# A change to a kernel

A Trainium2 kernel in raw Bass for eight cores. Each change is traced through the code before it is run; then its result is given, and at the end why.

## The inputs

From the reference program:

~~~python
D_MODEL = 1024
BATCH = 8
SEQ = 2048
DEPTH = 1
CHUNK = 128
A_GROUPS = 8
A_GROUP_DIM = D_MODEL // A_GROUPS
A_WIDTH = A_GROUPS * A_GROUP_DIM
B_HEADS = 16
B_HEAD_DIM = D_MODEL // B_HEADS
B_WIDTH = B_HEADS * B_HEAD_DIM
DILATED_PATTERNS = ((128, 1), (512, 4), (2048, 16))
N_BRANCHES = 2
D_FF = 4 * D_MODEL
EPS = 1e-6
IN_SPLITS = (A_WIDTH, 2 * A_WIDTH, 2 * A_WIDTH + B_WIDTH, 2 * A_WIDTH + 2 * B_WIDTH,
             2 * A_WIDTH + 3 * B_WIDTH, 2 * A_WIDTH + 3 * B_WIDTH + D_MODEL)
IN_COLS = 2 * A_WIDTH + 3 * B_WIDTH + N_BRANCHES * D_MODEL
kernel_name = "hybrid_gmlp_dilated_alibi_block"
def setup_inputs(seed: int = 0) -> dict:
    key = jax.random.key(seed)
    ks = jax.random.split(key, 20)
    f32 = jnp.float32
    def nrm(k, shape, scale):
        return jax.random.normal(k, shape, f32) * scale
    def gain(k, n):
        return 1.0 + nrm(k, (DEPTH, n), 0.02)
    return {
        "x": nrm(ks[0], (BATCH, SEQ, D_MODEL), 1.0),
        "norm_mix_pre": gain(ks[1], D_MODEL),
        "w_in": nrm(ks[2], (DEPTH, D_MODEL, IN_COLS), D_MODEL ** -0.5),
        "b_gate": nrm(ks[3], (DEPTH, N_BRANCHES, D_MODEL), 0.02),
        "ln_v_g": gain(ks[4], A_WIDTH),
        "ln_v_b": nrm(ks[5], (DEPTH, A_WIDTH), 0.02),
        "w_s": nrm(ks[6], (DEPTH, A_GROUPS, CHUNK, CHUNK), 0.5 * CHUNK ** -0.5),
        "b_s": 1.0 + nrm(ks[7], (DEPTH, A_GROUPS, CHUNK), 0.02),
        "w_a_proj": nrm(ks[8], (DEPTH, A_WIDTH, D_MODEL), A_WIDTH ** -0.5),
        "w_b_proj": nrm(ks[9], (DEPTH, B_WIDTH, D_MODEL), B_WIDTH ** -0.5),
        "w_out": nrm(ks[10], (DEPTH, D_MODEL, D_MODEL), D_MODEL ** -0.5),
        "norm_mix_post": gain(ks[11], D_MODEL),
        "norm_ffn_pre": gain(ks[12], D_MODEL),
        "w_ff1": nrm(ks[13], (DEPTH, D_MODEL, D_FF), D_MODEL ** -0.5),
        "w_ff2": nrm(ks[14], (DEPTH, D_FF, D_MODEL), D_FF ** -0.5),
        "norm_ffn_post": gain(ks[15], D_MODEL),
    }
~~~

## The kernel

This version passes the check below. Parts that the changes do not touch are left out, as marked.

~~~python
import math
from contextlib import ExitStack
import numpy as np
import ml_dtypes
import concourse.bass as bass
import concourse.mybir as mybir
from concourse.bass_utils import run_bass_kernel_spmd
F32 = mybir.dt.float32
BF16 = mybir.dt.bfloat16
AF = mybir.ActivationFunctionType
ALU = mybir.AluOpType
EPS = 1e-6
SEQ = 2048
DM = 1024
NCORES = 8
NHP = 8
K = 1024
class Stream:
    def __init__(self, e):
        self.e = e
        self.past = {}
    def wait_ge(self, sem, v):
        if v > self.past.get(id(sem), 0):
            self.e.wait_ge(sem, v)
            self.past[id(sem)] = v
FIRST = ("w6 g0 w16 t0 w4 t1 w4 t2 w4 t3 w6 k0 t4 q0 t5 w4 t6 v0 t7 v1 k1 t8 q1 t9 t10 v2 t11 v3 k2 t12 q2 t13 t14 v4 t15 v5 "
         "k3 q3 v6 v7").split()
# ... lines 28 to 34 stand in the diff
    PJ += [("v", _hp // 2 + 1, 4 * (_hp % 2) + _w) for _w in range(4)]
    for _w in range(4):
        PJ += [("k", _hp + 1, _w), ("q", _hp + 1, _w)]
for _w in range(4):
    PJ += [("k", 7, _w), ("q", 7, _w)]
NRAW = 7
PJ += [("r", n, hf) for n in range(NRAW) for hf in range(2)]
PJI = {t: i for i, t in enumerate(PJ)}
FBASE = [NFIRST + 12 * hp for hp in range(7)] + [NFIRST + 12 * 6 + 8]
# ... lines 44 to 50 stand in the diff
def fill_of(hp, k):
    a = FBASE[hp] + sum(FILL[hp][:k])
    return list(range(a, a + FILL[hp][k]))
def width(p, blocks):
    if p == 0:
        return 512 if blocks[1] < 15 else 384
    if p == 1:
        return 512 if blocks[1][1] < 3 else 384
    return 512
UORD = (0, 2, 1, 3, 4, 5, 6, 7)
UU = [(g, w) for g in UORD for w in range(4)]
UPE = ("u0 u1 u2 u3 a7 a8 u4 u5 u6 u7 u8 u9 u10 u11 a9 u12 a10 u13 B0 a11 u14 a12 u15 a13 a14 a15 u16 u17 u18 "
       "m0 m1 u19 m2 m3 u20 m4 m5 u21 m6 m7 u22 m8 m9 u23 m10 m11 u24 m12 m13 u25 m14 m15 u26 m16 m17 u27 m18 m19 u28 m20 m21 "
       "u29 m22 m23 u30 m24 m25 u31 m26 m27 p0.0 m28 m29 p0.1 m30 m31 p0.3").split()
UACT = ("u0 u1 a0 u2 a1 u3 a2 i0 a3 i1 a4 i2 u4 a5 u5 i3 u6 a6 u7 i4 u8 a7 u9 i5 u10 a8 u11 i6 a9 i7 u12 i8 a10 u13 i9 a11 i10 u14 a12 "
        "i11 u15 a13 i12 a14 i13 a15 i14 u16 u17 i15").split() + ["u%d" % k for k in range(18, 32)]
UDVE = ("S0 S1 W0 N0 S2 W1 N1 S3 N2 S4 N3 S5 N4 S6 N5 S7 N6 S8 N7 S9 N8 S10 N9 B0 S11 N10 X0 X1 S12 N11 X2 X3 S13 N12 X4 X5 S14 N13 X6 X7 "
        "S15 N14 N15").split()
UBANK = [(2, 3, 0, 1)[k % 4] for k in range(12)] + [0, 1, 0, 1] + [(4, 5, 0, 1, 2, 3)[k % 6] for k in range(16)]
def abank(n):
    return (6, 7) if n % 2 else (4, 5)
GPE = []
for _it in range(28):
    if _it == 0:
# ... lines 75 to 94 stand in the diff
    if i < 11:
        return ((4, 5), (0, 1), (6, 7))[(i - 4) % 3]
    return ((4, 5), (6, 7))[i % 2]
def tbank(i):
    return 3 if i <= 4 else 2 + i % 2
def rounds(g0):
    r = []
    for R in range(g0, 18):
        for g, j in ((R, 0), (R - 2, 5), (R - 1, 3), (R, 1), (R - 2, 6), (R - 1, 4), (R, 2)):
# ... lines 104 to 113 stand in the diff
def ring_slot(idx):
    return idx if idx < 4 else (0, 1, 2, 4, 3)[(idx - 4) % 5]
def ring_index(s, kind, n):
    return 30 * s + n if kind == 1 else 30 * s + 16 + n
def build_nc():
    nc = bass.Bass("TRN2", target_bir_lowering=False)
    def din(name, shape, dt=F32):
        return nc.dram_tensor(name, list(shape), dt, kind="ExternalInput").ap()
    x_d = din("x", [SEQ, DM])
    wqk_d = din("w_qk", [NHP, 128, 2048])
    wv_d = din("w_vb", [4, 128, 2048])
    wva_d = din("w_va", [4, 128, 2048])
    wu_d = din("w_u", [8, 128, 1024])
# ... lines 127 to 138 left out
    vscr_d = nc.dram_tensor("v_scr", [4, 4, 128, 4, 384], BF16).ap()
# ... lines 140 to 157 left out
    def ps(b):
        return psall[:, b, :]
# ... lines 160 to 180 left out
    wqk = [buf("wqk%d" % i, o * K, [8, 256]) for i, o in enumerate((144, 148, 60))]
# ... lines 182 to 198 left out
    wu = [buf("wu%d" % i, o * K, [8, 128]) for i, o in enumerate((132, 134, 140, 142, 128, 130, 136, 138))]
# ... lines 200 to 207 left out
    gv = [buf("gv%d" % i, o * K, [1024], F32) for i, o in enumerate((188, 192, 124))]
    hTc = [buf("hTc%d" % i, o * K, [8, 128]) for i, o in enumerate((64, 66, 68, 70, 92, 104, 160, 198, 200, 202))]
    tmpm = [buf("tmpm%d" % i, (204 + i) * K, [512]) for i in range(2)]
    raw = [buf("raw%d" % i, o * K, [1024], F32) for i, o in enumerate((112, 120, 128, 136, 88, 100, 72))]
# ... lines 212 to 218 left out
    xo = [buf("xo%d" % i, o * K, [1024], F32) for i, o in enumerate((176, 180, 144, 48, 52, 56, 60))]
    xslot = [0, 1, 2, 3, 4, 5, 6, 0, 1, 3, 4, 5, 6, 0, 1, 3]
    xn3 = [buf("xn3_%d" % i, o * K, [1024]) for i, o in enumerate((202, 44))]
# ... lines 222 to 224 left out
    junk5 = [buf("junk5%d" % i, o * K, [1024]) for i, o in enumerate((148, 36))]
    junk6 = [buf("junk6%d" % i, o * K, [1024]) for i, o in enumerate((150, 38))]
    tp = [buf("tp%d" % i, o * K, [1024], F32) for i, o in enumerate((40, 32))]
# ... lines 228 to 231 left out
    RO = [152, 160, 168, 192, 184]
    r1 = [buf("r1_%d" % i, o * K, [7, 4, 128]) for i, o in enumerate(RO)]
    r2 = [buf("r2_%d" % i, o * K, [8, 512]) for i, o in enumerate(RO)]
    sn = [buf("sn%d" % i, o * K, [512], F32) for i, o in enumerate((144, 146, 148, 150, 128, 130, 132, 134, 136, 138, 140, 142))]
# ... lines 236 to 239 left out
    XI = {}
# ... lines 241 to 245 left out
    XUSE = [(s, o, p) for s in range(2) for o in (5, 6) for p in range(4)]
    xi_nth = {u: sum(1 for v in XUSE[:i] if XI[v] == XI[u]) for i, u in enumerate(XUSE)}
# ... lines 248 to 260 left out
    d_x1, d_ra, d_rb = sems("d_x1", 7), sems("d_ra", 5), sems("d_rb", 5)
# ... lines 262 to 264 left out
    s_pj, s_pc, s_k0, s_k1, s_s, s_ex, s_mk, s_pt0, s_pt1, s_ln, s_rx, s_nm = [
        sem("s_" + n) for n in ("pj", "pc", "k0", "k1", "s", "ex", "mk", "pt0", "pt1", "ln", "rx", "nm")]
# ... lines 267 to 270 left out
    s_o, s_os, s_or, s_op, s_oa, s_oq, s_o2, s_on, s_ot, s_oc = [
        sem("s_" + n) for n in ("o", "os", "or", "op", "oa", "oq", "o2", "on", "ot", "oc")]
    s_f = sems("s_f", 7)
    s_sn1, s_sn2, s_sn3, s_re, s_e0, s_e1, s_e2, s_rl, s_hd, s_ts = [
        sem("s_" + n) for n in ("sn1", "sn2", "sn3", "re", "e0", "e1", "e2", "rl", "hd", "ts")]
    s_w2, s_sb, s_s1, s_ac, s_fs, s_ga, s_fr, s_fi = [sem("s_" + n) for n in ("w2", "sb", "s1", "ac", "fs", "ga", "fr", "fi")]
# ... lines 277 to 280 left out
    def conv_entry(i):
# ... lines 282 to 284 left out
        c = slice(2048 * h, 2048 * h + 2048)
        return w2b_d[q][:, c], w2_d[q][:, c]
    def tensor(e):
        s = Stream(e)
        def mm(out, l, r, start, stop):
            return e.matmul(out, lhsT=l, rhs=r, start=start, stop=stop, skip_group_check=True)
# ... lines 291 to 298 left out
        def transposes(bk, src):
            pbf = ps(bk).bitcast(BF16)
            for kc in range(8):
                t = e.transpose(out=pbf[:, 128 * kc:128 * kc + 128], in_=src[:, 128 * kc:128 * kc + 128], identity=ident[:])
            return t
        def project(G):
            kind, a, b = PJ[G]
            bk = (7, 6)[G % 2]
            s.wait_ge(s_gb, 2)
            s.wait_ge(s_pc, G - 1)
            if kind in "kq":
# ... lines 310 to 312 left out
                for kc in range(8):
                    m = mm(ps(bk), wqk_of(a)[:, kc, 128 * j:128 * j + 128], hT[:, kc, 512 * b:512 * b + 512], kc == 0, kc == 7)
            elif kind == "v":
                s.wait_ge(d_wv[a % 2], 16 * (a // 2 + 1))
                for u in range(2):
                    i = 2 * b + u
                    wait_tile(i)
                    for kc in range(8):
                        m = mm(ps(bk)[:, 256 * u:256 * u + 256], hT[:, kc, 128 * i:128 * i + 128], wvb[a % 2][:, kc, :], kc == 0 and u == 0, kc == 7)
            else:
                s.wait_ge(s_hc, a + 1)
                s.wait_ge(d_wva, 64)
                for kc in range(8):
                    m = mm(ps(bk), hTc[a][:, kc, :], wva[:, kc, 512 * b:512 * b + 512], kc == 0, kc == 7)
# ... lines 327 to 329 left out
        def scores(n):
# ... lines 331 to 338 left out
            for i, blk in enumerate(blocks):
                for hh in range(2):
                    rows = slice(64 * hh, 64 * hh + 64)
# ... lines 342 to 352 left out
                    t = mm(psall[:, sb + hh, n0:n0 + nn], kk, qq, i == 0, i == len(blocks) - 1)
            t.then_inc(s_s, 1)
        def pv(hp, c):
            idx, d, sd, hj = 4 * hp + c, hp % 2, (hp // 2) % 2, hp % 2
            s.wait_ge(s_nm, 2 * idx)
            s.wait_ge(d_v0[d], 64 * (hp // 2 + 1))
            s.wait_ge(d_v1[d], 16 * (hp // 2 + 1))
            def out(hh, m0, mn):
                return ps(4 + hh).rearrange("p (a m) -> p a m", a=4)[:, :, m0:m0 + mn]
            for j in range(8):
                s.wait_ge(s_mk, 20 * hp + j + 1)
                for i, blk in enumerate((2 * j, 2 * j + 1)):
                    w = 16 if blk < 15 else 8
                    for hh in range(2):
                        r = PT0[(8 * hp + j) % NP0][:, hh, 256 * i + 4 * w * c:256 * i + 4 * w * c + 4 * w]
                        m = mm(out(hh, 8 * blk, w), V0[d][:, blk, 64 * hh:64 * hh + 128], r.rearrange("p (a m) -> p a m", a=4),
                               blk == 0, False)
                if c == 3:
                    m.then_inc(s_pt0, 1)
            for n2 in range(2):
                s.wait_ge(s_mk, 20 * hp + 8 + 3 * c + n2 + 1)
                for i in range(2):
                    b = 2 * n2 + i
                    w = 64 if b < 3 else 32
                    for hh in range(2):
                        r = PT12[(3 * idx + n2) % NP12][:, hh, 256 * i:256 * i + 4 * w]
                        m = mm(out(hh, 32 * b, w), V1[d][:, 4 * c + b, 64 * hh:64 * hh + 128], r.rearrange("p (a m) -> p a m", a=4), False, False)
                m.then_inc(s_pt1, 1)
            s.wait_ge(s_mk, 20 * hp + 8 + 3 * c + 3)
            for a in range(4):
                for hh in range(2):
                    m = mm(ps(4 + hh)[:, 128 * a:128 * a + 128], stg[sd][:, 4 * c + a, hj, 64 * hh:64 * hh + 128],
                           PT12[(3 * idx + 2) % NP12][:, hh, 128 * a:128 * a + 128], False, a == 3)
            m.then_inc(s_pt1, 1)
        G = 0
        for t in FIRST:
            n = int(t[1:])
            if t[0] == "w":
                s.wait_ge(s_pi, 1)
                for _ in range(n):
                    mm(ps(2), warm[:, 0:128], warm[:], True, True)
            elif t[0] == "g":
                s.wait_ge(s_vi, 2)
                s.wait_ge(d_grow, 16)
                for hf in range(2):
                    mm(ps(6 + hf), ones1[0:1, :], grow[0:1, 512 * hf:512 * hf + 512], True, True).then_inc(s_gn, 1)
            elif t[0] == "t":
                s.wait_ge(d_c0, 32)
                s.wait_ge(s_xn, n + 1)
                if n >= 4:
                    wait_tile(n - 4)
                transposes((4, 5, 0, 1)[n % 4], xn[n % NXN]).then_inc(s_tr, 1)
            else:
                project(G)
                G += 1
        for hp in range(NHP):
            for k in range(10):
                scores(20 * hp + 2 * k)
                scores(20 * hp + 2 * k + 1)
                for G in fill_of(hp, k):
# ... lines 413 to 420 stand in the diff
        srcs = (hT, hT, yaT, ybT)
        rot = [(int(t[1:3]), int(t[4])) for t in GPE if t[0] == "p" and t[1:3] in ("28", "29", "30", "31")]
        def gate_done(it, j):
            s.wait_ge((s_th[0], s_th[1], s_m2, s_m3)[j], it + 1)
        def gate_product(it, j):
            cb, w = it // 4, it % 4
            if it < 28:
                bk = 4 * (it % 2) + j
                if it < 2:
                    used = [k for k in range(32) if UBANK[k] == bk]
                    if used:
                        s.wait_ge(s_ug, used[-1] + 1)
# ... lines 433 to 436 left out
            else:
                r = rot.index((it, j))
                bk = r % 3
                if r >= 3:
                    gate_done(*rot[r - 3])
                else:
                    gate_done(26, bk)
# ... lines 444 to 448 left out
            for kc in range(8):
                m = mm(ps(bk), wg[cb % 2][:, j, kc, :], srcs[j][:, kc, 512 * w:512 * w + 512], kc == 0, kc == 7)
            m.then_inc(s_gp[j], 1)
        for t in UPE:
            n = int(t[1:].split(".")[0])
            if t[0] == "p":
                gate_product(n, int(t[-1]))
            elif t[0] == "u":
                g, w = UU[n]
                bk = UBANK[n]
                before = [k for k in range(n) if UBANK[k] == bk]
                if before:
                    s.wait_ge(s_ug, before[-1] + 1)
                elif bk < 4:
# ... lines 463 to 465 left out
                if bk in (4, 5):
                    s.wait_ge(s_ge, 2 * 14 + 2)
                s.wait_ge(*((d_wu[g // 2], 32) if g < 4 else (d_wu[2], 64)))
                for kc in range(8):
                    m = mm(ps(bk), wu[g][:, kc, :], hT[:, kc, 512 * w:512 * w + 512], kc == 0, kc == 7)
                m.then_inc(s_u, 1)
            elif t[0] == "a":
# ... lines 473 to 478 left out
                for hf in range(2):
                    if n >= 9:
                        s.wait_ge(s_ge, 2 * (n - 2) + hf + 1)
                    for kc in range(8):
                        m = mm(ps(abank(n)[hf]), hc[:, kc, :], wva[:, kc, 512 * hf:512 * hf + 512], kc == 0, kc == 7)
                    m.then_inc(s_va, 1)
            elif t[0] == "B":
# ... lines 486 to 488 left out
                for hf in range(2):
                    mm(ps(2 + hf), onesf[:], wsTf[:, 512 * hf:512 * hf + 512], True, True).then_inc(s_gn, 1)
            else:
# ... lines 492 to 496 left out
                po = ps(6 + n % 2).rearrange("p (t b m) -> p t b m", t=16, b=4)
                for bi in range(4):
                    m = mm(po[:, :, bi, :], gc[:, (4 * n4 + bi + 6) % 16, 128 * g:128 * g + 128], wsT[:, g, :].rearrange("p (t m) -> p t m", t=16),
                           bi == 0, bi == 3)
                m.then_inc(s_gm, 1)
        def ffn1(n, j, ba, bb):
            h, g = n // 16, n % 16
            n1, n2 = slice(1024 * h, 1024 * h + 512), slice(1024 * h + 512, 1024 * h + 1024)
            idx = ring_index(h, 1, g)
            wt = r1[ring_slot(idx)]
            first = [i for i in range(idx + 1) if ring_slot(i) == ring_slot(idx)]
            s.wait_ge(d_ra[ring_slot(idx)], 16 * len(first))
            if j >= 2 and j != 5:
                s.wait_ge(d_rb[ring_slot(idx)], 16 * len([i for i in first if i % 30 < 16]))
            bk = (ba, bb, ba, bb, ba, ba, bb)[j]
# ... lines 512 to 525 left out
            for kc in range(4):
                r = (h2T[:, kc, n1], h2T[:, 4 + kc, n1], TB[:, 1, kc, :], TB[:, 0, kc, :], h2T[:, kc, n2], TB[:, 2, kc, :], h2T[:, 4 + kc, n2])[j]
                m = mm(ps(bk), wt[:, WSTEP[j], kc, :], r, j in (0, 1, 3) and kc == 0, kc == 3)
            m.then_inc(s_f[j], 1)
        def out_proj(i, q):
            hf = q // 2
            if q == 0:
# ... lines 533 to 535 left out
                bk = obank(i)
                before = [k for k in range(i) if obank(k) == bk]
                if before:
                    s.wait_ge(s_oa if before[-1] < NEARLY else s_op, before[-1] + 1)
                elif bk == (4, 5):
                    gate_done(27, 0)
                    gate_done(27, 1)
                elif bk == (6, 7):
# ... lines 544 to 548 left out
            for kc in range(4 * (q % 2), 4 * (q % 2) + 4):
                m = mm(ps(obank(i)[hf]), merged[:, kc, 128 * i:128 * i + 128], wout[:, kc, 512 * hf:512 * hf + 512], kc == 0, kc == 7)
# ... lines 551 to 563 left out
        for t in GPE:
            if t[0] == "p":
                gate_product(int(t[1:].split(".")[0]), int(t[-1]))
            elif t[0] == "o":
                i = int(t[1:].split(":")[0])
                for q in (int(t[-1]),) if ":" in t else range(4):
                    out_proj(i, q)
            elif t[0] == "t":
                out_transpose(int(t[1:]))
            else:
                n, j = int(t[1:].split(".")[0]), int(t[-1])
                if j < 2:
                    if n == 0:
                        s.wait_ge(s_op, 9)
                    else:
                        s.wait_ge(s_re if j == 0 else s_e2, n)
                ffn1(n, j, 0, 1)
        A = {"A11": lambda g, c: hid[:, g, 0, c], "A12": lambda g, c: hid[:, g, 1, c],
             "A22": lambda g, c: hid[:, g, 1, 512 + c.start:512 + c.stop],
# ... lines 583 to 593 stand in the diff
                        s.wait_ge(s_re if j == 0 else s_e2, n - 3)
                    elif h == 0:
                        if ba == 4:
                            s.wait_ge(s_op, 15)
                        elif ba == 6:
                            s.wait_ge(s_op, 16)
                        elif ba == 0:
                            s.wait_ge(s_re if j == 0 else s_e2, NMIX)
                        else:
# ... lines 603 to 639 stand in the diff
            return e.activation(out=out, in_=src, func=AF.Square, accum_out=acc)
        s.wait_ge(s_vi, 1)
        e.activation(out=stat[:, 63:64], in_=stat[:, 62:63], func=AF.Exp)
        for t in FIRST_ACT:
            n = int(t[1:])
            if t[0] == "s":
                s.wait_ge(d_x[n % NX], 16 * (n // NX + 1))
                s.wait_ge(s_sq, n)
                square(junk[:], xt[n % NX][:], stat[:, n:n + 1]).then_inc(s_sq, 1)
            else:
                s.wait_ge(s_tr, n + 1)
                e.activation(out=hT[:, :, 128 * n:128 * n + 128], in_=ps((4, 5, 0, 1)[n % 4]).bitcast(BF16).rearrange("p (k t) -> p k t", k=8),
                             func=AF.Copy).then_inc(s_hta, 1)
# ... lines 653 to 658 left out
            lo = 64 * hh
            s.wait_ge(s_pt1, 3 * idx + 3)
            s.wait_ge(s_nm, 2 * (idx - 2) + 2)
            e.activation(out=Lr[idx % 2][lo:lo + 64, :], in_=psr(4 + hh, 64 - lo, 128 - lo), func=AF.Ln).then_inc(s_ln, 1)
        def rexp(idx):
            s.wait_ge(s_ln, 2 * idx + 2)
            e.activation(out=Lr[idx % 2][:], in_=Lr[idx % 2][:], func=AF.Exp, scale=-1.0).then_inc(s_rx, 1)
        for hp in range(NHP):
            for k in range(10):
                n = 20 * hp + 2 * k
                exp(n)
                if k in (1, 2) and hp:
                    ln(4 * hp - 1, k - 1)
# ... lines 672 to 679 stand in the diff
        ln(31, 0)
        ln(31, 1)
        rexp(31)
        for t in UACT:
            n = int(t[1:])
            if t[0] == "u":
                g, w = UU[n]
                s.wait_ge(s_u, n + 1)
                e.activation(out=yaT[:, g, 512 * w:512 * w + 512], in_=ps(UBANK[n]), func=AF.Gelu_apprx_tanh).then_inc(s_ug, 1)
            elif t[0] == "a":
                s.wait_ge(s_gc, n - 2)
                for hf in range(2):
                    hs = slice(512 * hf, 512 * hf + 512)
                    if n < NRAW:
                        s.wait_ge(s_pc, PJI["r", n, hf] + 1)
                        src = raw[n][:, hs]
                    else:
                        s.wait_ge(s_va, 2 * (n - NRAW) + hf + 1)
                        src = ps(abank(n)[hf])
                    s.wait_ge(s_rx, 32)
                    e.activation(out=gv[n % 3][:, hs], in_=src, func=AF.Gelu_apprx_tanh).then_inc(s_ge, 1)
# ... lines 701 to 704 left out
        def tanh(it, j):
# ... lines 706 to 708 left out
            bk = 4 * (it % 2) + j
            if it >= 28:
                bk = [t for t in GPE if t[0] == "p" and t[1:3] in ("28", "29", "30", "31")].index("p%d.%d" % (it, j)) % 3
            e.activation(out=sg[it % 2][j][:], in_=ps(bk), func=AF.Tanh, scale=0.5,
                         bias=small[:, bg_c + 8 * j + cb:bg_c + 8 * j + cb + 1]).then_inc(s_th[j], 1)
        def snap(dst, bk, sig):
            e.activation(out=dst[:], in_=ps(bk), func=AF.Copy).then_inc(sig, 1)
        def ffn1(n, j, bk):
            h, g = n // 16, n % 16
            s.wait_ge(s_f[j], n + 1)
            if j == 5:
                e.activation(out=hid[:, g, 1, 0:512], in_=ps(bk), func=AF.Relu).then_inc(s_re, 1)
                return
            k = {0: 0, 2: 1, 4: 2}[j]
            users = (s_e0, s_e2, s_e1)
            if n < NMIX:
# ... lines 725 to 728 left out
            else:
                dst = snap_buf(h, g, k)
                if h == 0 and g == NMIX:
                    s.wait_ge(d_x1[2], 16)
                    s.wait_ge(s_on, 3)
                if (h == 0 and g >= NMIX + 4) or (h == 1 and g >= 4):
# ... lines 735 to 738 left out
            snap(dst, bk, (s_sn1, s_sn2, s_sn3)[k])
        def snap_buf(h, g, k):
            return sn[(3 * (g - NMIX) + k) % 12] if h == 0 else sn[(3 * g + k + 8) % 12]
        def square_sum(h, o, p):
            q = 16 * h + 4 * (1, 4, 5, 6).index(o) + p
            s.wait_ge(s_fs, q)
            if o == 5:
                s.wait_ge(s_w2, f2count(h, o, 1, p))
                src = ps(p)
            else:
                s.wait_ge(s_ac, 12 * h + {1: 0, 4: 4, 6: 8}[o] + p + 1)
                src = sn[{1: 0, 4: 8, 6: 4}[o] + p][:]
            col = {1: 8, 4: 13, 5: 12, 6: 9}[o]
            square(junk4[:], src, st[p][:, col:col + 1]).then_inc(s_fs, 1)
        for it in range(30):
            tanh(it, 0)
            tanh(it, 1)
        for t in OACT:
            if t[0] == "h":
                tanh(int(t[1:3]), int(t[-1]))
            elif t[0] in "1234":
                ffn1(int(t[2:]), {"1": 0, "2": 2, "3": 4, "4": 5}[t[0]], 0)
            else:
# ... lines 762 to 772 stand in the diff
                if h == 1 and q == 0:
                    square_sum(0, 6, 3)
            for o in range(7):
                for p in range(4):
                    if o in (0, 3, 4):
                        s.wait_ge(s_w2, f2count(h, o, 1, p))
                        if o == 0:
                            s.wait_ge(s_e2, 16 * h + 16)
                        snap(sn[{0: 0, 3: 4, 4: 8}[o] + p], p, s_sb)
                    elif o in (1, 5) or (o == 6 and (h == 1 or p < 3)):
                        square_sum(h, o, p)
                if o == 4:
                    for p in range(4):
                        square_sum(h, 4, p)
    def out_act(s, e, square, kind, i):
# ... lines 788 to 800 left out
        else:
            s.wait_ge(s_ot, i + 1)
            e.activation(out=h2T[:, :, 128 * i:128 * i + 128], in_=ps(tbank(i)).bitcast(BF16).rearrange("p (k t) -> p k t", k=8),
                         func=AF.Copy).then_inc(s_oc, 1)
    def vector(e):
# ... lines 806 to 814 left out
        for hf in range(2):
            s.wait_ge(s_gn, hf + 1)
            e.tensor_copy(out=gbc[:, 512 * hf:512 * hf + 512], in_=ps(6 + hf)).then_inc(s_gb, 1)
# ... lines 818 to 820 left out
        def copy_proj(G):
            kind, a, b = PJ[G]
            src = ps((7, 6)[G % 2])
            s.wait_ge(s_pj, G + 1)
            if kind == "k":
                e.tensor_copy(out=KT[a % 2][:, 512 * b:512 * b + 512], in_=src).then_inc(s_pc, 1)
            elif kind == "q":
                e.tensor_copy(out=QT[a % 2][:, 512 * b:512 * b + 512], in_=src).then_inc(s_pc, 1)
            elif kind == "v":
                o = stg[a % 2][:, 2 * b:2 * b + 2, :, :].rearrange("p t h (s c) -> p (t h) s c", s=3)[:, :, 0:3:2, :]
                e.tensor_copy(out=o, in_=src.rearrange("p (a s c) -> p a s c", a=4, s=2)).then_inc(s_pc, 1)
            else:
                e.tensor_copy(out=raw[a][:, 512 * b:512 * b + 512], in_=src).then_inc(s_pc, 1)
        def copy_k0(hp, w):
            s.wait_ge(s_pc, PJI["k", hp, w] + 1)
            o0 = KT0[hp % 2][:].rearrange("p (b t m a) -> p t a b m", b=16, t=4, a=4)[:, w]
            k = KT[hp % 2][:, 512 * w:512 * w + 512].rearrange("p (a m) -> p a m", a=4)
            e.tensor_copy(out=o0, in_=k.rearrange("p a (b m) -> p a b m", b=16)).then_inc(s_k0, 1)
        G = 0
        for t in FIRST_DVE:
# ... lines 841 to 847 left out
            elif t[0] == "c":
                s.wait_ge(s_tr, n + 1)
                e.tensor_copy(out=hT[:, :, 128 * n:128 * n + 128],
                              in_=ps((4, 5, 0, 1)[n % 4]).bitcast(BF16).rearrange("p (k t) -> p k t", k=8)).then_inc(s_htd, 1)
# ... lines 852 to 856 left out
        def mask(n):
# ... lines 858 to 877 left out
            else:
                o0 = 256 * p
                a, w = (16, 8) if p == 0 else (4, 32)
                f = lambda t: t[:, :, 256:384].rearrange("p h (a q) -> p h a q", a=a)
                tt(pt[:, :, 0:256], et[:, :, 0:256], eb[:, :, o0:o0 + 256], ALU.mult)
                tt(f(pt), f(et), eb[:, :, o0:o0 + 256].rearrange("p h (a q) -> p h a q", a=a)[:, :, :, 0:w], ALU.mult).then_inc(s_mk, 1)
        def norms(idx):
            hp, c = idx // 4, idx % 4
            s.wait_ge(s_rx, idx + 1)
            for hh in range(2):
                lo = 64 * hh
                tt(ybT[lo:lo + 64, hp, 512 * c:512 * c + 512], psr(4 + hh, lo, lo + 64), Lr[idx % 2][lo:lo + 64, :], ALU.mult).then_inc(s_nm, 1)
        def copy(G):
            copy_proj(G)
            if PJ[G][0] == "k":
                copy_k0(PJ[G][1], PJ[G][2])
        left = []
        for hp in range(NHP):
            for k in range(10):
                n = 20 * hp + 2 * k
                F = fill_of(hp, k)
                for G in left:
                    copy(G)
                left = []
                if k == 0 and hp:
# ... lines 903 to 910 stand in the diff
                        copy(G)
                elif len(F) == 2:
                    copy(F[0])
                    left = F[1:]
                else:
                    left = F
                mask(n + 1)
        norms(30)
        for G in left + list(range(len(PJ) - 2, len(PJ))):
            copy(G)
        norms(31)
        def stats(n):
# ... lines 923 to 929 left out
        for t in UDVE:
# ... lines 931 to 945 left out
            elif t[0] == "B":
                s.wait_ge(d_bs, 16)
                for g in range(8):
                    s.wait_ge(s_gn, 2 + g // 4 + 1)
                    c = slice(128 * g, 128 * g + 128)
                    stt(BS[:, c], ps(2 + g // 4)[:, 128 * (g % 4):128 * (g % 4) + 128], small[:, lb_c + g:lb_c + g + 1], BS[:, c], ALU.mult,
# ... lines 952 to 960 left out
        for m0 in range(0, 32, 2):
            for m in (m0, m0 + 1):
# ... lines 963 to 966 left out
                stt(tmpm[m % 2][:], ps(6 + m % 2), small[:, lg_c + g:lg_c + g + 1], Rx[:, g, :], ALU.mult, ALU.add).then_inc(s_gt, 1)
# ... lines 968 to 973 left out
        rot = [(int(t[1:3]), int(t[4])) for t in GPE if t[0] == "p" and t[1:3] in ("28", "29", "30", "31")]
        def merge(it):
            cb, w = it // 4, it % 4
            bk = [4 * (it % 2) + j if it < 28 else rot.index((it, j)) % 3 for j in range(4)]
# ... lines 978 to 980 left out
            stt(g[1][:], g[1][:], 1.0, ps(bk[3]), ALU.add, ALU.mult).then_inc(s_m3, 1)
# ... lines 982 to 984 left out
            stt(m[:], g[0][:], 1.0, ps(bk[2]), ALU.add, ALU.mult).then_inc(s_m2, 1)
# ... lines 986 to 1003 left out
        def ffn1(n, k, bk):
            h, g = n // 16, n % 16
            if n < NMIX:
                a = [sne[(3 * g + j) % 8] for j in range(3)]
            elif h == 0:
                a = [sn[(3 * (g - NMIX) + j) % 12] for j in range(3)]
            else:
                a = [sn[(3 * g + j + 8) % 12] for j in range(3)]
            if k == 0:
# ... lines 1013 to 1021 left out
                tt(hid[:, g, 0, 0:512], ps(bk), a[0][:], ALU.add).then_inc(s_e0, 1)
            elif k == 1:
                s.wait_ge(s_f[3], n + 1)
                s.wait_ge(s_sn3, n + 1)
                tt(hid[:, g, 1, 512:1024], ps(bk), a[2][:], ALU.add).then_inc(s_e1, 1)
# ... lines 1027 to 1029 left out
            elif k == 2:
                s.wait_ge(s_f[6], n + 1)
                s.wait_ge(s_sn2, n + 1)
                tt(hid[:, g, 0, 512:1024], ps(bk), a[1][:], ALU.add).then_inc(s_e2, 1)
            else:
                s.wait_ge(s_e0, n + 1)
                s.wait_ge(s_e2, n + 1)
                e.tensor_scalar(out=hid[:, g, 0, :], in0=hid[:, g, 0, :], scalar1=0.0, scalar2=0.0, op0=ALU.max, op1=ALU.max).then_inc(s_rl, 1)
                s.wait_ge(s_re, n + 1)
                s.wait_ge(s_rl, 2 * n + 1)
                tt(hid[:, g, 1, :], hid[:, g, 1, :], hid[:, g, 1, :], ALU.mult).then_inc(s_hd, 1)
                s.wait_ge(s_rl, 2 * n + 2)
                tt(hid[:, g, 0, :], hid[:, g, 0, :], hid[:, g, 0, :], ALU.mult).then_inc(s_hd, 1)
        def token_sums(h, k):
            n1, n2 = slice(1024 * h, 1024 * h + 512), slice(1024 * h + 512, 1024 * h + 1024)
# ... lines 1045 to 1061 left out
        def out_row(kind, i):
            u, x_ = st[i % 4], xo[xslot[i]]
            b0 = obank(i)[0]
            pp = psall[:, b0:b0 + 2, :].rearrange("p b c -> p (b c)")
            if kind == "p":
                s.wait_ge(s_or, 2 * i + 2)
                s.wait_ge(d_gain, 32)
                if i < NEARLY:
                    m = stt(pp, pp, u[:, 4:5], gpost[:], ALU.mult, ALU.mult)
                else:
                    s.wait_ge(s_oa, i - 1)
                    if i == NEARLY:
                        s.wait_ge(s_gp[3], 32)
                    m = stt(tp[i % 2][:], pp, u[:, 4:5], gpost[:], ALU.mult, ALU.mult)
                m.then_inc(s_op, 1)
            elif kind == "a":
                s.wait_ge(s_op, i + 1)
                s.wait_ge(d_x[xslot[i]], 32 + 16 * xslot[:i + 1].count(xslot[i]))
                tt(x_[:], pp if i < NEARLY else tp[i % 2][:], x_[:], ALU.add).then_inc(s_oa, 1)
            else:
                s.wait_ge(s_o2, 2 * i + 2)
                s.wait_ge(d_gain, 32)
                s.wait_ge(s_oa, i + 1)
                b = 0 if i < NEARLY else i % 2
                before = [k for k in range(i) if (0 if k < NEARLY else k % 2) == b]
                if before:
                    s.wait_ge(s_ot, before[-1] + 1)
                stt(xn3[b][:], x_[:], u[:, 7:8], gpre[:], ALU.mult, ALU.mult).then_inc(s_on, 1)
# ... lines 1090 to 1093 left out
        for t in ODVE:
# ... lines 1095 to 1102 left out
            else:
                out_row(t[0], int(t[1:]))
        def acc(h, o, p):
            q = (1, 4, 6).index(o)
            d = sn[(0, 8, 4)[q] + p]
            s.wait_ge(s_w2, f2count(h, o, 1, p))
            s.wait_ge(s_sb, 12 * h + (0, 8, 4)[q] + p + 1)
            tt(d[:], ps(4 + p), d[:], ALU.add).then_inc(s_ac, 1)
        def gained(h, o, p):
            q = (1, 4, 5, 6).index(o)
            hf = 1 if o in (4, 6) else 0
            src = ps(p) if o == 5 else sn[(0, 8, 0, 4)[q] + p][:]
            s.wait_ge(s_fs, 16 * h + 4 * q + p + 1)
            s.wait_ge(s_vi, 8)
            tt(src, src, gfin[:, 512 * hf:512 * hf + 512], ALU.mult).then_inc(s_ga, 1)
        def fin(h, o, p):
            u = (h, o, p)
            c0 = 12 if o == 5 else 8
            s.wait_ge(s_fr, 16 * h + 8 * (o == 6) + 2 * p + 2)
            s.wait_ge(s_ga, 16 * h + 4 * (o - 3) + p + 1)
            s.wait_ge(d_xi[XI[u]], 16 * xi_nth[u] + 16)
            for hf in range(2):
                src = (ps(p), sn[8 + p][:])[hf] if o == 5 else (sn[p][:], sn[4 + p][:])[hf]
                x_ = xi_half(u, hf)
                stt(x_, src, st[p][:, c0 + 3:c0 + 4], x_, ALU.mult, ALU.add).then_inc(s_fi, 1)
        def end_half(h):
            fin(h, 6, 2)
            gained(h, 6, 3)
# ... lines 1131 to 1137 stand in the diff
                if q == 0:
                    s.wait_ge(s_hd, 32 * h + 8 * g4 + 8)
                    if h:
                        s.wait_ge(s_w2, 40)
                    tt(S1[:, gs, :], hid[:, gs, 0, 512:1024], hid[:, gs, 1, 512:1024], ALU.add).then_inc(s_s1, 1)
                else:
                    s.wait_ge(s_s1, w0 + 2 * g4 + 1)
                    tt(hid[:, gs, 0, 512:1024], hid[:, gs, 0, 0:512], hid[:, gs, 0, 512:1024], ALU.subtract).then_inc(s_s1, 1)
            for q, (g, j) in enumerate(rounds(g0)):
                n, bb = 16 * h + g, pairs[(g - g0) % 4][1]
                if j == 1:
                    ffn1(n, 0, bb)
                elif j == 6:
                    ffn1(n, 2, bb)
                    ffn1(n, 3, bb)
                elif j == 4:
                    ffn1(n, 1, bb)
# ... lines 1155 to 1160 stand in the diff
                    e.tensor_scalar(out=gfin[:], in0=gfin[:], scalar1=math.sqrt(DM), scalar2=0.0, op0=ALU.mult, op1=ALU.add).then_inc(s_vi, 1)
                if h == 1 and (g, j) == (0, 1):
                    end_half(0)
            s1_sum(0, 3)
            s1_sum(1, 3)
            for p in range(4):
                acc(h, 1, p)
                if p:
                    gained(h, 1, p - 1)
            gained(h, 1, 3)
            for hh in range(2):
                for p in range(4):
                    gs, c = slice(8 * hh, 8 * hh + 8), slice(128 * p, 128 * p + 128)
                    q = w0 + 8 + 2 * (4 * hh + p)
                    s.wait_ge(s_w2, f2count(h, 2, hh, p))
                    tt(S1[:, gs, c], S1[:, gs, c], hid[:, gs, 0, c], ALU.subtract).then_inc(s_s1, 1)
                    s.wait_ge(s_s1, q + 1)
                    s.wait_ge(s_w2, f2count(h, 1, hh, p))
                    tt(hid[:, gs, 1, c], hid[:, gs, 1, c], S1[:, gs, c], ALU.subtract).then_inc(s_s1, 1)
# ... lines 1180 to 1200 left out
    def gpsimd(e):
        s = Stream(e)
        def rstd(src, mid, dst, sc, eps, half, sig, count):
            e.tensor_scalar(out=mid, in0=src, scalar1=sc, scalar2=eps, op0=ALU.mult, op1=ALU.add).then_inc(sig, 1)
            s.wait_ge(sig, count)
            e.tensor_tensor(out=dst, in0=mid, in1=half, op=ALU.pow).then_inc(sig, 1)
        def load(out, src, sig):
            e.dma_start(out=out, in_=src).then_inc(sig, 16)
# ... lines 1209 to 1214 left out
        def convert(i):
            out, src = conv_entry(i)
            s.wait_ge(d_cv[i % 2], 16 * (i // 2))
            e.dma_start(out=out, in_=src).then_inc(d_cv[i % 2], 16)
# ... lines 1219 to 1246 left out
        for hp in range(NHP):
# ... lines 1248 to 1335 left out
        for t in OACT:
# ... lines 1337 to 1368 left out
    def sync(e):
        s = Stream(e)
        def load(out, src, sig):
            e.dma_start(out=out, in_=src).then_inc(sig, 16)
# ... lines 1373 to 1379 left out
        def load_v(hp):
            d, pr = hp % 2, hp // 2
            s.wait_ge(d_vs, 64 * (pr + 1))
            src = vscr_d[pr].rearrange("c m a x -> (c m a) x")[:, 192 * d:192 * d + 192]
            s0 = src.rearrange("(c b q) x -> c q b x", c=4, q=32)
            for c in range(4):
                load(V0[d][32 * c:32 * c + 32, :, :], s0[c], d_v0[d])
            load(V1[d][:], src.rearrange("(b p) x -> p b x", p=128), d_v1[d])
# ... lines 1388 to 1406 left out
        for hp in range(NHP):
# ... lines 1408 to 1463 left out
            else:
                stored(22)
            load(xo[j][:], toks(x_d, i), d_x[j])
        def store_x1(i):
            s.wait_ge(s_oa, i + 1)
            e.dma_start(out=x1_d[i], in_=xo[xslot[i]][:]).then_inc(d_x1[xslot[i]], 16)
        def ring_wait(idx):
            slot = ring_slot(idx)
            before = [i for i in range(idx) if ring_slot(i) == slot]
            if before:
                b = before[-1]
                h, r = b // 30, b % 30
# ... lines 1476 to 1482 stand in the diff
                stored(29 + slot)
            elif slot == 3:
                s.wait_ge(s_mg, 32)
            else:
                s.wait_ge(s_op, 16)
                s.wait_ge(s_on, 16)
        def load_w1(h, g):
            idx = ring_index(h, 1, g)
            ring_wait(idx)
            stored(g)
            wt = r1[ring_slot(idx)]
            load(wt[:, 0:3].rearrange("p q k c -> p (q k c)"), w1b_d[g][:, 512:2048], d_ra[ring_slot(idx)])
            load(wt[:, 3:7].rearrange("p q k c -> p (q k c)"), w1c_d[g], d_rb[ring_slot(idx)])
        def load_w2(h, o, hh):
            idx = ring_index(h, 2, 2 * o + hh)
            ring_wait(idx)
            src, q = PROD[o][1:3]
            if src == "c":
                for g in range(8 * hh, 8 * hh + 8):
                    stored(16 + g)
            load(r2[ring_slot(idx)][:].rearrange("p g c -> p (g c)"), (w2b_d if src == "b" else w2c_d)[q][:, 4096 * hh:4096 * hh + 4096],
                 d_ra[ring_slot(idx)])
# ... lines 1505 to 1592 left out
        for b in range(8):
            last = [u for u in XUSE if XI[u] == b][-1]
            s.wait_ge(d_xi[b], 16 * xi_nth[last] + 48)
# ... lines 1596 to 1678 left out
~~~

## The check

Each version is built for the chip and then run in the instruction-level simulator with its race detector on. The run must end, and the outputs must be finite and agree with the reference within bounds. A version can fail by a data race, a semaphore race, a deadlock, NaN or inf, wrong values, a read of memory that it has not written, or a refusal by the build. The simulator fills memory that was never written with NaN and refuses most reads of bytes that still belong to an earlier tile.

## Change 1, to the kernel above

~~~diff
--- before.py
+++ after.py
@@ -28,7 +28,7 @@
 FIRST_ACT = "s0 s1 s2 c0 s3 s4 c2 s5 s6 s7 s8 c4 s9 s10 c6 s11 s12 s13 c8 s14 s15 c10 c12 c14".split()
 FIRST_DVE = ("x0 x1 x2 c1 x3 x4 c3 x5 x6 k0 x7 K0 q0 c5 x8 x9 v0 c7 v1 x10 x11 k1 x12 q1 c9 x13 v2 c11 x14 v3 x15 k2 c13 K1 q2 "
              "K2 v4 c15 v5 k3 K3 q3 v6 v7").split()
-FILL = [[2, 1, 2, 1, 2, 0, 2, 0, 2, 0]] * 6 + [[1, 1, 1, 1, 1, 0, 2, 0, 1, 0]] + [[2, 1, 2, 1, 2, 0, 2, 0, 2, 0]]
+FILL = [[2, 1, 2, 1, 2, 1, 1, 0, 2, 0]] + [[2, 1, 2, 1, 2, 0, 2, 0, 2, 0]] * 5 + [[1, 1, 1, 1, 1, 0, 2, 0, 1, 0]] + [[2, 1, 2, 1, 2, 0, 2, 0, 2, 0]]
 PJ = [(t[0], 0, int(t[1:])) for t in FIRST if t[0] in "kqv"]
 NFIRST = len(PJ)
 for _hp in range(6):
@@ -44,7 +44,8 @@
 JOBS = [(0, (2 * j, 2 * j + 1)) for j in range(8)]
 for _c in range(4):
     JOBS += [(1, ((_c, 0), (_c, 1))), (1, ((_c, 2), (_c, 3))), (2, tuple(4 * _c + a for a in range(4)))]
-PVSLOT = {5: 0, 7: 1, 9: 2}
+PVSLOT = [{6: 0, 7: 1, 9: 2}] + [{5: 0, 7: 1, 9: 2}] * 7
+NMSLOT = [{7: 0, 8: 1}] + [{6: 0, 8: 1}] * 7
 NP0, NP12 = 9, 6
 NCV = [3, 3, 2, 3, 3, 3, 3, 0]
 CVN = [sum(NCV[:i]) for i in range(9)]
@@ -75,20 +76,20 @@
         GPE += ["p1.0", "p1.1", "p0.2", "p1.3", "p1.2"]
     elif _it > 1:
         GPE += ["p%d.%d" % (_it, j) for j in (0, 1, 3, 2)]
-GPE += ("p28.0 p28.1 p28.3 p28.2 p29.0 p29.1 o0 p29.3 p29.2 o1 p30.0 p30.1 p30.3 p30.2 o2 t0 p31.0 p31.1 p31.3 p31.2 o3 t1 "
-        "o4 o5 t2 o6 t3 o7 t4 o8 t5 o9 t6 o10 t7").split()
+GPE += ("p28.0 p28.1 p28.3 p28.2 p29.0 p29.1 o0 p29.3 p29.2 o1 p30.0 p30.1 p30.3 p30.2 o2 p31.0 p31.1 t0 p31.3 p31.2 o3 "
+        "o4 t1 o5 t2 o6 t3 o7 t4 o8 t5 o9 t6 o10 t7").split()
 OACT = ("s0 q0 s1 h30.0 h30.1 q1 s2 c0 h31.0 h31.1 q2 s3 c1 s4 q3 s5 q4 c2 s6 q5 c3 s7 q6 c4 s8 q7 c5 s9 q8 c6 s10 q9 c7").split()
 ODVE = ("p0 a0 b29 p1 m30 a1 n0 b30 p2 m31 a2 n1 b31 p3 a3 n2 p4 a4 n3 p5 a5 n4 p6 a6 n5 p7 a7 n6 p8 a8 n7 p9 a9 n8 T0 T1 e0.0 p10 a10 "
         "n9 T2 T3 n10 e1.0").split()
 NMIX = 5
-GPE += "f0.0 f0.1 t8 o11:0 o11:1 f0.2 f0.3 t9 o11:2 f0.4 o11:3 t10 f0.5 f0.6".split()
-OACT += "1.0 c8 q10 2.0 c9 3.0 s11 c10 4.0".split()
+GPE += "f0.0 f0.1 t8 o11:0 o11:1 o11:2 f0.2 f0.3 t9 o11:3 f0.4 f0.5 f0.6 t10".split()
+OACT += "1.0 c8 q10 2.0 c9 s11 3.0 4.0 c10".split()
 for _k in range(1, NMIX):
     GPE += ("f%d.0 f%d.1 o%d:0 o%d:1 f%d.2 f%d.3 o%d:2 f%d.4 o%d:3 t%d f%d.5 f%d.6"
             % (_k, _k, 11 + _k, 11 + _k, _k, _k, 11 + _k, _k, 11 + _k, 10 + _k, _k, _k)).split()
     OACT += ["1.%d" % _k, "q%d" % (10 + _k), "2.%d" % _k, "3.%d" % _k, "s%d" % (11 + _k), "4.%d" % _k, "c%d" % (10 + _k)]
     ODVE += ["e2.%d" % (_k - 1), "p%d" % (10 + _k), "a%d" % (10 + _k), "e0.%d" % _k, "e3.%d" % (_k - 1), "n%d" % (10 + _k), "e1.%d" % _k]
-ODVE += ["e2.4", "p15", "a15", "e3.4"]
+ODVE += ["e2.4", "e3.4"]
 def obank(i):
     if i < 4:
         return ((4, 5), (6, 7))[i % 2]
@@ -104,10 +105,14 @@
             if g0 <= g < 16:
                 r.append((g, j))
     return r
+def pairs_of(h):
+    return ((4, 5), (0, 1), (6, 7), (2, 3)) if h == 0 else ((0, 1), (2, 3), (4, 5), (6, 7))
 WSTEP = (0, 1, 4, 3, 5, 2, 6)
 PROD = (("A11", "b", 1, 0, True), ("A12", "b", 2, 4, True), ("S", "c", 0, 4, True), ("S", "c", 1, 0, False), ("S3", "c", 2, 0, False),
         ("A22", "c", 3, 0, False), ("A12", "b", 3, 4, False))
 def prod_order(s, o):
+    if (s, o) == (0, 0):
+        return [(h, p) for h in range(2) for p in (2, 3, 0, 1)]
     return [(h, p) for h in range(2) for p in range(4)] if o < 5 + (s == 0) else [(h, p) for p in range(4) for h in range(2)]
 def f2count(s, o, h, p):
     return 56 * s + 8 * o + prod_order(s, o).index((h, p)) + 1
@@ -413,8 +418,8 @@
                     project(G)
                 if k == 0 and hp:
                     pv(hp - 1, 3)
-                if k in PVSLOT:
-                    pv(hp, PVSLOT[k])
+                if k in PVSLOT[hp]:
+                    pv(hp, PVSLOT[hp][k])
         for G in range(len(PJ) - 2, len(PJ)):
             project(G)
         pv(7, 3)
@@ -583,11 +588,41 @@
              "S3": lambda g, c: hid[:, g, 0, 512 + c.start:512 + c.stop], "S": lambda g, c: S1[:, g, c]}
         for h in range(2):
             g0 = NMIX if h == 0 else 0
-            pairs = ((4, 5), (6, 7), (0, 1), (2, 3)) if h == 0 else ((0, 1), (2, 3), (4, 5), (6, 7))
+            pairs = pairs_of(h)
+            def second(o, hh, p):
+                nm, src, q, bank0, start = PROD[o]
+                idx = ring_index(h, 2, 2 * o + hh)
+                slot = ring_slot(idx)
+                s.wait_ge(d_ra[slot], 16 * len([i for i in range(idx + 1) if ring_slot(i) == slot]))
+                bk = bank0 + p
+                if o == 0:
+                    s.wait_ge(s_hd, 32 * h + 16 * hh + 16)
+                    if hh == 0:
+                        last = [g for g in range(g0, 16) if pairs[(g - g0) % 4][0] == p // 2 * 2][-1]
+                        s.wait_ge(s_e2 if p % 2 else s_re, 16 * h + last + 1)
+                elif o == 1:
+                    s.wait_ge(s_hd, 32 * h + 32)
+                elif o == 2:
+                    s.wait_ge(s_s1, 24 * h + 8)
+                    s.wait_ge(s_ac, 12 * h + p + 1)
+                elif o == 3:
+                    s.wait_ge(s_sb, 12 * h + p + 1)
+                    s.wait_ge(s_s1, 24 * h + 8 + 2 * (4 * hh + p) + 1)
+                elif o == 4:
+                    s.wait_ge(s_sb, 12 * h + 4 + p + 1)
+                elif o == 5:
+                    s.wait_ge(s_sb, 12 * h + 8 + p + 1)
+                elif o == 6:
+                    s.wait_ge(s_s1, 24 * h + 8 + 2 * (4 * hh + p) + 2)
+                    s.wait_ge(s_ac, 12 * h + 4 + p + 1)
+                for g in range(8):
+                    m = mm(ps(bk), A[nm](8 * hh + g, slice(128 * p, 128 * p + 128)), (r2[slot])[:, g, :],
+                           start and hh == 0 and g == 0, hh == 1 and g == 7)
+                m.then_inc(s_w2, 1)
             for q, (g, j) in enumerate(rounds(g0)):
                 n = 16 * h + g
                 ba, bb = pairs[(g - g0) % 4]
-                if h == 0 and q == 7:
+                if h == 0 and q == 10:
                     out_transpose(15)
                 if j < 2:
                     if g - g0 >= 4:
@@ -603,37 +638,12 @@
                             s.wait_ge(s_oc, 16)
                     else:
                         s.wait_ge(*{0: (s_fi, 4), 2: (s_fi, 8), 4: (s_ac, 10), 6: (s_ac, 12)}[ba])
+                if (g, j) == (15, 5):
+                    second(0, *prod_order(h, 0)[0])
                 ffn1(n, j, ba, bb)
-            for o, (nm, src, q, bank0, start) in enumerate(PROD):
-                for hh, p in prod_order(h, o):
-                    idx = ring_index(h, 2, 2 * o + hh)
-                    slot = ring_slot(idx)
-                    s.wait_ge(d_ra[slot], 16 * len([i for i in range(idx + 1) if ring_slot(i) == slot]))
-                    bk = bank0 + p
-                    if o == 0:
-                        s.wait_ge(s_hd, 32 * h + 16 * hh + 16)
-                        if hh == 0:
-                            last = [g for g in range(g0, 16) if pairs[(g - g0) % 4][0] == p // 2 * 2][-1]
-                            s.wait_ge(s_e2 if p % 2 else s_re, 16 * h + last + 1)
-                    elif o == 1:
-                        s.wait_ge(s_hd, 32 * h + 32)
-                    elif o == 2:
-                        s.wait_ge(s_s1, 24 * h + 8)
-                        s.wait_ge(s_ac, 12 * h + p + 1)
-                    elif o == 3:
-                        s.wait_ge(s_sb, 12 * h + p + 1)
-                        s.wait_ge(s_s1, 24 * h + 8 + 2 * (4 * hh + p) + 1)
-                    elif o == 4:
-                        s.wait_ge(s_sb, 12 * h + 4 + p + 1)
-                    elif o == 5:
-                        s.wait_ge(s_sb, 12 * h + 8 + p + 1)
-                    elif o == 6:
-                        s.wait_ge(s_s1, 24 * h + 8 + 2 * (4 * hh + p) + 2)
-                        s.wait_ge(s_ac, 12 * h + 4 + p + 1)
-                    for g in range(8):
-                        m = mm(ps(bk), A[nm](8 * hh + g, slice(128 * p, 128 * p + 128)), (r2[slot])[:, g, :],
-                               start and hh == 0 and g == 0, hh == 1 and g == 7)
-                    m.then_inc(s_w2, 1)
+            for o in range(7):
+                for hh, p in prod_order(h, o)[1 if o == 0 else 0:]:
+                    second(o, hh, p)
     def scalar(e):
         s = Stream(e)
         def square(out, src, acc):
@@ -672,8 +682,8 @@
                 exp(n + 1)
                 if k == 2 and hp:
                     rexp(4 * hp - 1)
-                if k in PVSLOT:
-                    idx = 4 * hp + PVSLOT[k]
+                if k in PVSLOT[hp]:
+                    idx = 4 * hp + PVSLOT[hp][k]
                     ln(idx, 0)
                     ln(idx, 1)
                     rexp(idx)
@@ -762,11 +772,11 @@
                 out_act(s, e, square, t[0], int(t[1:]))
         for h in range(2):
             g0 = NMIX if h == 0 else 0
-            pairs = ((4, 5), (6, 7), (0, 1), (2, 3)) if h == 0 else ((0, 1), (2, 3), (4, 5), (6, 7))
+            pairs = pairs_of(h)
             for q, (g, j) in enumerate(rounds(g0)):
-                if h == 0 and q == 2:
+                if h == 0 and q == 4:
                     out_act(s, e, square, "q", 15)
-                if h == 0 and q == 8:
+                if h == 0 and q == 11:
                     out_act(s, e, square, "c", 15)
                 if j in (0, 2, 4, 5):
                     ffn1(16 * h + g, j, pairs[(g - g0) % 4][0])
@@ -903,8 +913,8 @@
                     norms(4 * hp - 2)
                 elif k == 4 and hp:
                     norms(4 * hp - 1)
-                elif k in (6, 8):
-                    norms(4 * hp + k // 2 - 3)
+                elif k in NMSLOT[hp]:
+                    norms(4 * hp + NMSLOT[hp][k])
                 mask(n)
                 if k == 0:
                     for G in F:
@@ -1131,7 +1141,7 @@
             fin(h, 6, 3)
         for h in range(2):
             g0 = NMIX if h == 0 else 0
-            pairs = ((4, 5), (6, 7), (0, 1), (2, 3)) if h == 0 else ((0, 1), (2, 3), (4, 5), (6, 7))
+            pairs = pairs_of(h)
             w0 = 24 * h
             def s1_sum(q, g4):
                 gs = slice(4 * g4, 4 * g4 + 4)
@@ -1155,6 +1165,9 @@
                     if g > 4 and g % 4 in (1, 2):
                         s1_sum(g % 4 - 1, g // 4 - 1)
                 if h == 0 and (g, j) == (NMIX, 1):
+                    out_row("p", 15)
+                    out_row("a", 15)
+                if h == 0 and (g, j) == (NMIX + 1, 1):
                     out_row("n", 15)
                 if h == 0 and (g, j) == (NMIX + 1, 6):
                     s.wait_ge(d_gfin, 16)
@@ -1476,7 +1489,7 @@
                 if r < 16:
                     s.wait_ge(s_f[6], 16 * h + r + 1)
                 else:
-                    s.wait_ge(s_w2, f2count(h, (r - 16) // 2, (r - 16) % 2, 3))
+                    s.wait_ge(s_w2, max(f2count(h, (r - 16) // 2, (r - 16) % 2, p) for p in range(4)))
             elif slot == 0:
                 s.wait_ge(s_gp[2], 32)
             elif slot in (1, 2):
~~~

### Trace

1. The hunks in diff order:
 - FILL row 0 becomes `[2,1,2,1,2,1,1,0,2,0]`: projection jobs, banks 6/7, `s_pj`, `s_pc`.
 - PVSLOT is per-hp and NMSLOT is new: pv (banks 4/5, `s_pt1`), ln/rexp, norms (`s_nm`).
 - GPE moves t0, t1, t10 and the o11 quarters. OACT moves s11, 3.0, 4.0 and c10. ODVE loses p15 and a15.
 - `pairs_of(0)` swaps the second and third bank pairs. `prod_order(0,0)` runs p as 2, 3, 0, 1.
 - TensorE: `second()` replaces the inline loop, and its first call is hoisted before `(15, 5)`. out_transpose(15) goes to q 10.
 - ScalarE: q15 goes to q 4, c15 to q 11.
 - VectorE: p15/a15 at `(5, 1)`, n15 at `(6, 1)`.
 - `ring_wait` takes a max over p.

2. FILL. The new row sums to 2+1+2+1+2+1+1+0+2 = 12, so FBASE still fits. Relative jobs are k4: 6,7; k5: 8; k6: 9; k8: 10,11. Does a bank get reused before its copy? Job 8 waits for the copy of job 6, made by VectorE at k4 through `copy(F[0])`. Job 9 waits for job 7, copied as `left` at k5. With one job, `left = F`, so 8 is copied at k6 and 9 at k7. Job 11 needs 9, already copied. `s.wait_ge(s_pc, G - 1)` closes it.

3. PVSLOT in hp 0: pv(0,0) at k6, pv(0,1) at k7, pv(0,2) at k9. pv(0,0) needs `s_mk` 11, meaning masks through n=10, which VectorE issues at k5. ScalarE at k6 does exp 12, 13, then ln(0) on `s_pt1` 3, then rexp. VectorE at k7 does norms(0) on `s_rx` 1, before mask(14). pv(0,1) waits `s_nm` 2 from that. norms(1) at k8 follows rexp(1) at k7; pv(0,2) at k9 waits `s_nm` 4. Each link points to an earlier slot.

4. Could the later pv starve PT12? NP12 is 6 and mask(14) is item 6, slot 0, needing pv(0,0)'s first release. TensorE issues that at k6; VectorE reaches mask(14) at k7. Items 8 and 9 at k8 need up to `s_pt1` 4, from pv(0,1) at k7. Scores(14) and (15) need exps through 13, before ln(0) on ScalarE. No cycle.

5. t0 after p31.0 and p31.1. ScalarE has c0 before h31.0; does TensorE now wait on h31 before t0? The rot order is unchanged: p31.0 is r=12, waiting on rot[9] = 30.1 (h30.1, before c0). p31.1 is r=13, waiting on rot[10] = 30.3, `s_m3` 31, from VectorE's m30, fed by h30.1. p31.2 is r=15, waiting on 31.0, hence h31.0, hence c0; t0 stands before it. o4 before t1: banks (4,5) wait for tile 2, and a2 precedes n1 on VectorE. n2 waits `s_ot` 2 from t1; o4 does not need n2. Closed.

6. The f0 segment. TensorE: f0.0 f0.1 t8 o11:0-2 f0.2 f0.3 t9 o11:3 f0.4 f0.5 f0.6 t10. ScalarE: 1.0 c8 q10 2.0 c9 s11 3.0 4.0 c10. s11 needs o11:3, before f0.4. o11 takes banks (6,7), last held by tile 9, and p9 is early in ODVE. e1.0 needs f0.3 and 3.0; n10, before it, needs q10. t10 needs n10, already ahead. f1.0 and f1.1 wait on 4.0 and e2.0; neither needs c10. No loop.

7. Swapped pairs: g5 (4,5), g6 (0,1), g7 (6,7), g8 (2,3). First-use waits key on `ba`, not on g. g5: `s_op` 15, and obank(14) is (4,5). g6: `s_re`/`s_e2` 5, the mixed products of n=4. g7: `s_op` 16, and obank(15) is (6,7). g8: `s_oc` 16, covering transposes in banks 2 and 3. ScalarE and VectorE call the same `pairs_of`, so readers agree.

8. Rounds for h=0: q0 (5,0), q1 (5,1), q2 (5,2), q3 (6,0), q4 (5,3), q5 (6,1), q6 (5,4), q7 (6,2), q8 (7,0), q9 (5,5), q10 (6,3), q11 (7,1), q15 (8,0). VectorE runs p15 and a15 after e0 of g5, which needs f5.1 (q1) and the snap at q0. ScalarE's q15 at q4 waits on a15. n15 follows e0 of g6, needing f6.1 (q5) and the q3 snap. TensorE's (7,0) at q8 needs `s_op` 16; t15 at q10 needs n15; c15 at q11 needs t15; (8,0) at q15 needs `s_oc` 16. All go forward.

9. Does the sync queue close a cycle? Ring index 7 is slot 4, waiting `s_op` 16 and `s_on` 16. It feeds (7,0) at q8; n15 depends only on TensorE up to q5, hence on indices 5 and 6. Those wait `s_f[6]` 2 and 3. The place of `store_x1(15)`, which waits `s_oa` 16, relative to loads 5 and 6 is in left-out lines; if it came before load 5, f5.1 would starve a15. The printed lines do not show that.

10. Operands of the moved rows. a15 waits `s_op` 16 before reading tp[1]; p15 waits `s_oa` 14, freeing tp[1] from tile 13. n15 waits `s_oa` 16, `s_o2` 32 and tile 13's transpose. The Trainium skill warns that VectorE's drain does not make same-engine read-after-write safe; these waits supply it. Which junk half q15 uses is left out; index 1 (36, 38 KiB) touches none of the sn buffers printed.

11. The hoisted product. h=0 starts with (0,2), bank 2. Pair (2,3) serves g8 and g12, so `last` = 12 and the wait is `s_re` 13; (12,5) is in round 14, well before (15,5) in round 17. No later ffn1 uses bank 2. Its `start` flag clears that bank only, as the skill's PSUM page states for a first matmul. Index 16 is slot 2, previous user 11, waiting `s_f[6]` 12, already issued. `s_hd` 16 covers g0-7. For h=1 it is (0,0), bank 0, last g=12, `s_re` 29; g13-15 use other banks.

12. For the rest of o=0, p=0 and 1 find last g=14 and wait `s_re`/`s_e2` 15; p=3 waits `s_e2` 13. `[1 if o == 0 else 0:]` skips exactly the hoisted pair, so 56 increments per half stay and f2count matches issue order. With p=1 now last in each hh, the old constant 3 would free a ring slot early; the max covers it. ScalarE snaps p 0 to 3 on `f2count(h,0,1,p)` = 7, 8, 5, 6, each met.

13. The riskiest new access is the early product into bank 2 beside running ffn1; `s.wait_ge(s_e2 if p % 2 else s_re, 16 * h + last + 1)` closes it. The residual doubt is the unseen sync order around `store_x1(15)`, which would hang. The printed lines carry no fault, so the forecast is that the version passes.

Verdict before the run: it passes the check (chance of passing: 80 in 100).

### Result

The version passed the check.

## Why change 1 passed

A near version failed with a data race:

~~~text
RaceCondition: Single-core race (core 0)
WRITE(sb_r2_2_197) without proper synchronization with prior op READ(sb_r2_2_197) which is PE instruction #6025, but this WRITE is only synchronized with PE instructions through #6016. The current op is SDMA packets on HWDGE queue of SP (qSPDynamicHW) engines 0,1,2,3,4,5,6,7,8,9,10,11,12,13,14,15 (#226 on engine 0).
Prior Instruction I-7227 :  PE Matmult out=[dt.float32@pst_set+512:[[4096, 128], [1, 512]]] in=[dt.bfloat16@sb_r2_2_197_set:[[4096, 128], [1, 512]], dt.bfloat16@sb_hid_186_set+128:[[32768, 128], [1, 128]]] start_tensor_calc=True stop_tensor_calc=False tile_size=(128, 128) tile_position=(0, 0) 
[cut]
~~~

From that version to this one:

~~~diff
--- before.py
+++ after.py
@@ -1490,5 +1490,5 @@
                     s.wait_ge(s_f[6], 16 * h + r + 1)
                 else:
-                    s.wait_ge(s_w2, f2count(h, (r - 16) // 2, (r - 16) % 2, 3))
+                    s.wait_ge(s_w2, max(f2count(h, (r - 16) // 2, (r - 16) % 2, p) for p in range(4)))
             elif slot == 0:
                 s.wait_ge(s_gp[2], 32)
~~~

The easiest place to break was the freeing of a weight slot after its first product. `prod_order` now gives `(2, 3, 0, 1)` for `(s, o) == (0, 0)`, so p=3 is the second product of each half, not the fourth. Ring index 16 holds the weights of o=0, hh=0 in slot 2; index 21 (o=2, hh=1) reloads that slot.

With the old constant, `f2count(0, 0, 0, 3)` is 2, so SP may issue the DMA while p=0 and p=1 still have to read the slot. The new `max(... for p in range(4))` is 4, the count after p=1. For hh=1 the two values are 6 and 8.

The near version's message fits. The read blamed has output `pst_set+512` (bank 1), `hid` offset 128 and `start_tensor_calc=True`, which is p=1, g=0. The write is ordered only through #6016; adding p=0's eight matmuls and one gives #6025.

The rule comes from the code and the message: the wait must cover the last issued reader of the slot. In the kernel before the change p ran 0 to 3, so constant 3 was the last reader. The DMA page's rule that the issuing sequencer does the waiting fits this.

On a chip. No chip run of this version is shown, and a pass in the simulator leaves that open.

The trace in hindsight. The forecast was right. Step 12 decided it: "the old constant 3 would free a ring slot early; the max covers it". Step 13 instead ranked the bank 2 product as riskiest; its wait does hold.

Step 12 is false for h=1: "`f2count(h,0,1,p)` = 7, 8, 5, 6" holds for h=0 only; for h=1 the counts are 61, 62, 63, 64. There p=3, not p=1, is last in each hh, and the last g is 12 for p=1 and 13 for p=2 and 3.

Step 3's "Each link points to an earlier slot" is false as worded: ln(0) at k6 waits on pv(0,0) at k6, and pv(0,1) at k7 waits on norms(0) at k7. The chain pv(0,0), ln(0), rexp(0), norms(0), pv(0,1) still has no cycle.

Steps 4, 9 and 10 lean on left-out lines. The pass settles step 9's doubt about `store_x1(15)` and shows no race from step 10's junk half.

To carry over. When a change reorders the products that read a shared weight slot, recount every wait that names one fixed product as the last reader, and check that it equals the highest count among all readers.
